# A change to a kernel

A Trainium2 kernel in Tile. Each change is traced through the code before it is run; then its result is given, and at the end why.

## The inputs

From the reference program:

~~~python
D_MODEL = 1024
BATCH = 1
SEQ = 512
DEPTH = 2
CTX_LEN = 256
GRID_W = 64
N_MIXERS = 3
N_MOD = 9
MACARON_WEIGHT = 0.5
D_FF = 256 * ((8 * D_MODEL // 3 + 255) // 256)
NORM_EPS = 1e-6
ROPE_THETA = 10000.0
Q_BLOCK = 128
DA_HEAD_DIM = 64
DA_HEADS = D_MODEL // (2 * DA_HEAD_DIM)
DA_WIDTH = DA_HEADS * 2 * DA_HEAD_DIM
HG_KEY = 128
HG_VAL = 128
HG_HEADS = D_MODEL // HG_VAL
HG_KW = HG_HEADS * HG_KEY
HG_VW = HG_HEADS * HG_VAL
HG_CHUNK = 64
GQA_HEAD_DIM = 128
GQA_Q_HEADS = D_MODEL // GQA_HEAD_DIM
GQA_KV_HEADS = GQA_Q_HEADS // 4
GQA_GROUP = GQA_Q_HEADS // GQA_KV_HEADS
GQA_Q_W = GQA_Q_HEADS * GQA_HEAD_DIM
GQA_KV_W = GQA_KV_HEADS * GQA_HEAD_DIM
N_DA = (DEPTH + N_MIXERS - 1) // N_MIXERS
N_HG = (DEPTH + N_MIXERS - 2) // N_MIXERS
N_GQA = (DEPTH + N_MIXERS - 3) // N_MIXERS
kernel_name = "hybrid_interleaved_dit_block"
_drawn_inputs = setup_inputs
def setup_inputs(seed: int = 0) -> dict:
    key = jax.random.key(seed)
    ks = jax.random.split(key, 24)
    def nrm(k, shape, scale):
        return scale * jax.random.normal(k, shape, jnp.float32)
    def gain(k, shape):
        return 1.0 + 0.02 * jax.random.normal(k, shape, jnp.float32)
    return {
        "x": nrm(ks[0], (BATCH, SEQ, D_MODEL), 1.0),
        "c": nrm(ks[1], (BATCH, D_MODEL), 1.0),
        "ctx": nrm(ks[2], (BATCH, CTX_LEN, D_MODEL), 1.0),
        "c_ctx": nrm(ks[3], (D_MODEL,), 1.0),
        "w_mod": nrm(ks[4], (DEPTH, D_MODEL, N_MOD * D_MODEL), 0.5 * D_MODEL ** -0.5),
        "b_mod": nrm(ks[5], (DEPTH, N_MOD * D_MODEL), 0.01),
        "norm_g": gain(ks[6], (DEPTH, 6, D_MODEL)),
        "ffn_w_in": nrm(ks[7], (DEPTH, 2, D_MODEL, 2 * D_FF), D_MODEL ** -0.5),
        "ffn_w_out": nrm(ks[8], (DEPTH, 2, D_FF, D_MODEL), D_FF ** -0.5),
        "da_w_qkv": nrm(ks[9], (N_DA, D_MODEL, 3 * DA_WIDTH), D_MODEL ** -0.5),
        "da_lambda": nrm(ks[10], (N_DA, 4, DA_HEAD_DIM), 0.1),
        "da_subln": gain(ks[11], (N_DA, 2 * DA_HEAD_DIM)),
        "da_w_o": nrm(ks[12], (N_DA, DA_WIDTH, D_MODEL), DA_WIDTH ** -0.5),
        "hg_w_in": nrm(ks[13], (N_HG, D_MODEL, 3 * HG_KW + 2 * HG_VW), D_MODEL ** -0.5),
        "hg_lower_bound": nrm(ks[14], (2, DEPTH, HG_KW), 0.5),
        "hg_norm": gain(ks[15], (N_HG, HG_VAL)),
        "hg_w_o": nrm(ks[16], (N_HG, HG_VW, D_MODEL), HG_VW ** -0.5),
        "gqa_w_qkv": nrm(ks[17], (N_GQA, D_MODEL, GQA_Q_W + 2 * GQA_KV_W), D_MODEL ** -0.5),
        "gqa_q_norm": gain(ks[18], (N_GQA, GQA_HEAD_DIM)),
        "gqa_k_norm": gain(ks[19], (N_GQA, GQA_HEAD_DIM)),
        "gqa_w_o": nrm(ks[20], (N_GQA, GQA_Q_W, D_MODEL), GQA_Q_W ** -0.5),
    }
def setup_inputs(seed=0):
    import zlib
    import numpy as np
    out = dict(_drawn_inputs(seed))
    spreads = {}
    factors = {'norm_g': 3.425, 'da_subln': 7.79, 'hg_lower_bound': 5.276, 'hg_norm': 8.0}
    for name, (base, spread) in spreads.items():
        noise = np.random.default_rng([zlib.crc32(name.encode()), seed]).standard_normal(out[name].shape)
        drawn = base * np.exp(spread * noise) if base else spread * noise
        out[name] = jnp.asarray(drawn.astype(out[name].dtype))
    for name, factor in factors.items():
        out[name] = (out[name] * factor).astype(out[name].dtype)
    return out
~~~

## The kernel

This version passes the check below. Parts that the changes do not touch are left out, as marked.

~~~python
import bisect
import math
from contextlib import ExitStack
from functools import partial
from itertools import chain
import concourse.bass as bass
import concourse.tile as tile
from concourse import mybir
from concourse._compat import with_exitstack
F32 = mybir.dt.float32
F32R = mybir.dt.float32r
U32 = mybir.dt.uint32
AF = mybir.ActivationFunctionType
ALU = mybir.AluOpType
AX = mybir.AxisListType
PSUM = bass.MemoryType.PSUM
DRAM = bass.MemoryType.DRAM
P = 128
D = 1024
KC = D // P
NLAT = 512
NCTX = 256
NTOK = NLAT + NCTX
LT = NLAT // P
CT = NCTX // P
NT = LT + CT
DFF = 2816
FC = DFF // P
EPS = 1e-6
HEADS = 8
TAIL = 5
NPAIR = HEADS // 2
LAM_INIT = 0.8 - 0.6 * math.exp(-0.3 * 0)
GROUPS = [(0, 1), (1, 3), (4, 3), (7, 3), (10, 3), (13, 3), (16, 3), (19, 3)]
# ... lines 35 to 60 left out
):
    nc = tc.nc
    ctx.enter_context(tc.manual_schedule())
    def pool(name, bufs=1, space=None, side=None):
        kw = {}
        if space is not None:
            kw["space"] = space
        if side is not None:
            kw["side"] = side
        return tc.tile_pool(name=name, bufs=bufs, reuse_waits="tile", **kw)
    dram = ctx.enter_context(tc.tile_pool(name="dram", bufs=1, space=DRAM))
    per = ctx.enter_context(pool("per"))
    rawp = ctx.enter_context(pool("rawp", 3))
    hlp = ctx.enter_context(pool("hlp", 3))
    sm = ctx.enter_context(pool("sm", 4))
    cur = {}
    def tmp(shape, dtype=F32):
        return cur["tmp"].tile(shape, dtype, tag="tmp", name="tmp")
# ... lines 79 to 81 left out
    def ps_mm(shape):
        return mmp.tile(shape, F32, tag="mm", name="mm")
    def ps_tp(shape):
        return tpp.tile(shape, F32, tag="tp", name="tp")
    def ps_gv(shape):
        return gvp.tile(shape, F32, tag="gv", name="gv")
    x_d = dram.tile([NT, P, D], F32, name="x_d")
    gg_d = [dram.tile([2, D], F32, name=f"gg_d{i}") for i in range(6)]
    on_d = [[dram.tile([P, NTOK], F32, name=f"on_d{l}_{h}") for h in range(HEADS)] for l in range(2)]
    st_d = {
        (p, w): dram.tile([4, 2, 2, 32, NTOK], F32, name=f"st_d{p}{w}") for p in range(NPAIR) for w in "qk"
    }
    ident = per.tile([P, P], F32, name="ident")
    ones = per.tile([P, 1], F32, name="ones")
    epsc = per.tile([P, 1], F32, name="epsc")
    halfc = per.tile([P, 1], F32, name="halfc")
    cs = per.tile([P, KC, 2], F32, name="cs")
    pick = per.tile([P, 2, 32], F32, name="pick")
    bm = per.tile([P, 2, 9, KC], F32, name="bm")
    ng = per.tile([P, 2, 6, KC], F32, name="ng")
    modF = per.tile([P, 2, 9, KC, 2], F32, name="modF")
    Af = per.tile([P, 6, KC, 2], F32, name="Af")
    GGf = per.tile([P, 6, 2, KC], F32, name="GGf")
    craw = sm.tile([P, KC, 2], F32, name="craw", bufs=1)
# ... lines 106 to 113 left out
    class Jobs:
        def __init__(self):
            self.jobs = []
            self.pos = {}
            self.loaded = 0
            self.done = 0
            self.raws = {}
            self.res = {}
            self.limit = 0
            self.load_limit = 1 << 30
            self.gates = {}
            self.open = {True}
            self.units = []
        def add(self, key, src, shape, use, gate=None, unit=False):
            self.pos[key] = len(self.jobs)
            if gate is not None:
                self.gates[len(self.jobs)] = gate
            if unit:
                self.units.append(len(self.jobs))
            self.jobs.append((key, src, shape, use))
        def load_to(self, n):
            while self.loaded < min(n, len(self.jobs), self.load_limit):
                key, src, shape, _ = self.jobs[self.loaded]
                r = rawp.tile(shape, F32, tag="raw", name="raw")
                nc.sync.dma_start(out=r, in_=src)
                self.raws[self.loaded] = r
                self.loaded += 1
        def upto(self, n):
            n = min(n, self.limit, len(self.jobs))
            while self.done < n and self.gates.get(self.done, True) in self.open:
                self.load_to(self.done + 1)
                key, _, _, use = self.jobs[self.done]
                self.res[key] = use(self.raws.pop(self.done))
                self.done += 1
                self.load_to(self.done + 3)
        def look(self, key, ahead):
            j = bisect.bisect_right(self.units, self.pos[key]) + ahead - 1
            self.upto(self.units[min(j, len(self.units) - 1)] + 1)
        def need(self, key, ahead=0):
            self.upto(self.pos[key] + 1)
            if ahead:
                self.look(key, ahead)
            return self.res.pop(key)
    J = Jobs()
    def split(dst_hi, dst_lo, src):
        nc.scalar.copy(out=dst_hi, in_=src)
        nc.vector.tensor_tensor(out=dst_lo, in0=src, in1=dst_hi.bitcast(F32), op=ALU.subtract)
    def conv_unit(raw):
        n = raw.shape
        hl = hlp.tile([P, 2] + list(n[1:]), F32R, tag="hl", name="hl")
        split(hl[:, 0], hl[:, 1], raw)
        return hl
    def conv_wo(raw):
        hl = cur["wo"].tile([P, 2, D], F32R, tag="wo", name="wo")
        split(hl[:, 0], hl[:, 1], raw)
        return hl
    def conv_on(l, h):
        def use(raw):
            n = NTOK if l == 0 else NLAT
            o = cur["oT"][:, h] if h < TAIL else cur["fp"].tile([P, 2, NTOK], F32R, tag="a", name="oa", bufs=3)
            split(o[:, 0, :n], o[:, 1, :n], raw)
            return o
        return use
    class Mods:
        def __init__(self):
            self.steps = iter(())
            self.left = 0
            self.loaded = []
            self.queue = []
            self.now = 0
            self.credit = 0.0
            self.busy = False
            self.g = None
# ... lines 187 to 201 left out
        def load(self):
            if self.todo:
# ... lines 204 to 206 left out
                r = pl.tile([P, D], F32, tag=tag, name="mw", bufs={"mr": 2, "a": 3, "wo": 3}[tag])
# ... lines 208 to 231 left out
        def chunks(self):
            for (l, part) in self.parts:
                nm = 1 if l == 1 and part >= 5 else 2
                for h in range(2):
                    while self.busy:
                        yield False
                    acc = cur["fp"].tile([P, 2, 512], F32, tag="acc", name="acc", bufs=1)
# ... lines 239 to 256 left out
        def after(self, n, fn):
            self.queue.append((self.now + n, fn))
# ... lines 259 to 278 left out
        def evac(self, g):
            self.ge = tmp([P, 256])
            nc.vector.tensor_copy(self.ge, g[:, 0:256])
# ... lines 282 to 305 left out
        def gains(self, g, si):
            nc.tensor.transpose(g[0:16, 0:128], GGf[:, si].rearrange("p m c -> p (m c)"), ident)
            gt = sm.tile([16, P], F32, tag="gt", name="gt", bufs=1)
            nc.vector.tensor_copy(gt, g[0:16, 0:128])
            nc.gpsimd.dma_start(out=gg_d[si].rearrange("m (c p) -> (m c) p", p=P), in_=gt)
            self.g = None
        def pace(self, slots):
            self.credit = min(self.credit + self.left / max(slots, 1), 2.5)
            self.burst = 1
            while self.credit >= 1.0 and next(self.steps, False):
                self.credit -= 1.0
                self.burst += 1
        def due(self):
            self.now += 1
            ready = [f for n, f in self.queue if n <= self.now]
            self.queue = [e for e in self.queue if e[0] > self.now]
            for f in ready:
                f()
    M = Mods()
    def load_gg(si):
        g = []
        for m in range(2):
            g.append(cur["mr"].tile([P, D], F32, tag="mr", name="gg"))
            nc.gpsimd.dma_start(out=g[m], in_=gg_d[si][m:m + 1, :].to_broadcast([P, D]))
        return g
    def rstd_of(src, halves=False):
        junk = tmp([P, D])
        ms = sm.tile([P, 1], F32, tag="ms", name="ms")
        parts = [slice(0, 512), slice(512, D)] if halves else [slice(0, D)]
        for i, sl in enumerate(parts):
            acc = ms if i == 0 else sm.tile([P, 1], F32, tag="ms2", name="ms2", bufs=2)
# ... lines 337 to 339 left out
        r = sm.tile([P, 1], F32, tag="rs", name="rs")
        nc.gpsimd.tensor_tensor(out=r, in0=ms, in1=epsc, op=ALU.add)
        nc.gpsimd.tensor_tensor(out=r, in0=r, in1=halfc, op=ALU.pow)
        return r
    class Ticker:
        def __init__(self):
            self.gen = None
            self.acc = 0.0
            self.every = 1.0
            self.now = 0.0
            self.due = []
        def later(self, delay, fn):
            self.due.append((self.now + delay, fn))
            self.due.sort(key=lambda e: e[0])
        def __call__(self, cost):
            self.now += cost
            while self.due and self.due[0][0] <= self.now:
                self.due.pop(0)[1]()
            self.acc += cost
            while self.acc >= self.every:
                self.acc -= self.every
                if self.gen is not None and next(self.gen, self) is self:
                    self.gen = None
        def finish(self):
            while self.due:
                self.due.pop(0)[1]()
            if self.gen is not None:
                for _ in self.gen:
                    pass
            self.gen = None
    class Events:
        def __init__(self, events, scale=1):
            self.events = sorted(((i * scale, f) for i, f in events), key=lambda e: e[0])
            self.n = 0
        def __call__(self, cost=None):
            self.n += 1
            while self.events and (cost is None or self.events[0][0] <= self.n):
                self.events.pop(0)[1]()
    class Boundary:
        def __init__(self, si, y, xt, gg, nxt, nt, last=False, spill=False):
            self.si, self.y, self.xt, self.gg, self.nxt, self.nt = si, y, xt, gg, nxt, nt
            self.last, self.spill = last, spill
            self.r = {}
            self.r2 = {}
            self.yg = {}
            self.hT = None
            self.units = 0
            self.rest = {}
            self.look = {}
        def stage_a(self, t):
            y = self.y
            self.r[t] = rstd_of(y[:, t], self.last and t == self.nt - 1)
            self.yg[t] = tmp([P, D])
            nc.vector.tensor_tensor(out=self.yg[t], in0=y[:, t], in1=self.gg[0 if t < LT else 1], op=ALU.mult)
        def stage_b(self, t):
            yg, xt = self.yg[t], self.xt
            halves = self.last and t == self.nt - 1
            for sl in [slice(0, 512), slice(512, D)] if halves else [slice(0, D)]:
                nc.vector.scalar_tensor_tensor(
                    out=xt[:, t, sl], in0=yg[:, sl], scalar=self.r[t], in1=xt[:, t, sl], op0=ALU.mult, op1=ALU.add)
                if self.last:
                    nc.sync.dma_start(out=out[t * P:(t + 1) * P, sl], in_=xt[:, t, sl])
        def stage_n(self, t):
            self.r2[t] = rstd_of(self.xt[:, t])
            if self.spill:
                nc.scalar.dma_start(out=x_d[t], in_=self.xt[:, t])
        def stage_c(self, t):
            nc.scalar.activation(out=self.y[:, t], in_=self.xt[:, t], func=AF.Copy, scale=self.r2[t])
        def tail(self, emit_tile, extra={}):
            n = self.nt
            A, Bs, N, C = self.stage_a, self.stage_b, self.stage_n, self.stage_c
            for t in range(n):
                end = t == n - 1
                ev = list(extra.get(t, ()))
                if t >= 1:
                    ev.append((3, lambda t=t: A(t - 1)))
                if t >= 2:
                    ev.append((1, lambda t=t: Bs(t - 2)))
                if t >= 2 and not self.last:
                    ev.append((7, lambda t=t: N(t - 2)))
                if t >= 3 and not self.last and not (end and n == NT):
                    ev.append((2, lambda t=t: C(t - 3)))
                if end and n == LT and not self.last:
                    ev.append((8, lambda: Bs(n - 2)))
                if end and n == NT:
                    ev += [(0, lambda: self.advance(1)), (5, lambda: self.advance(2))]
                emit_tile(t, Events(ev, 2 if end and self.last else 1), end and self.last)
            if self.last:
                Bs(n - 2)
                A(n - 1)
                Bs(n - 1)
            elif n == NT:
                self.advance(3)
                Bs(4)
                C(2)
                C(3)
                A(5)
                self.rest = {1: [(N, 4), (Bs, 5)], 2: [(C, 4)], 3: [(N, 5)], 4: [(C, 5)]}
            else:
                C(1)
                N(2)
                self.advance(1)
                A(3)
                self.advance(2)
                C(2)
                self.rest = {-1: [(Bs, 3)], 0: [(N, 3)], 1: [(C, 3)]}
        def advance(self, n):
            if self.hT is None:
                self.hT = new_hT()
            hT = self.hT
            l, s = divmod(self.nxt, 3)
            while self.units < min(n, 2 * self.nt):
                b, k2 = divmod(self.units, 4)
                self.units += 1
# ... lines 454 to 470 left out
        def stream(self, mm):
            self.advance(2)
            self.flush(-1)
            for j in range(2 * self.nt):
                self.advance(j + self.look.get(j, 3))
                mm(j // 4, (2 * (j % 4), 2 * (j % 4) + 1))
                self.flush(j)
        def flush(self, j):
            for f, t in self.rest.get(j, ()):
                f(t)
    def new_hT():
        return per.tile([P, KC, 2, NTOK], F32R, tag="hT", name="hT")
    PASSES = ((0, 0), (0, 1), (1, 0))
    def mm_k(ps_ap, w, mv, k, nk=KC):
        for i, (a, b) in enumerate(PASSES):
            nc.tensor.matmul(
                out=ps_ap, lhsT=w[a], rhs=mv[b],
                start=(k == 0 and i == 0), stop=(k == nk - 1 and i == 2))
    def proj_banks(blocks, tick=None):
        for k in range(KC):
            for i, (u, v) in enumerate(PASSES):
                for w, ps, hT, a, b in blocks:
                    nc.tensor.matmul(out=ps, lhsT=w[:, u, k], rhs=hT[:, k, v, a:b],
                                     start=(k == 0 and i == 0), stop=(k == KC - 1 and i == 2))
            if tick:
                tick(3 * sum(e[4] - e[3] for e in blocks) / 2400.0)
    def proj(w, hT, pt, a, b, tick=None):
        for k in range(KC):
            mm_k(pt, (w[:, 0, k], w[:, 1, k]), (hT[:, k, 0, a:b], hT[:, k, 1, a:b]), k)
            if tick:
                tick(3 * (b - a) / 2400.0)
    limits = {}
    def unit_src(ap, k=KC):
        return ap.rearrange("p (k f) -> p k f", k=k)
    def add_ffn(l, i):
        for c in range(FC):
            for gu in range(2):
                J.add(("w", l, i, c, gu), unit_src(w_in[l, i, c, gu]), [P, KC, P], conv_unit, unit=True)
            J.add(("wo", l, i, c), w_out[l, i, c * P:(c + 1) * P, :], [P, D], conv_wo,
                  gate=(l, i, [c0 for c0, n in GROUPS if c0 <= c < c0 + n][0]))
        limits["ffn", l, i] = len(J.jobs) + 3
    add_ffn(0, 0)
    for p in range(NPAIR):
        for w in range(2):
            for ab in range(2):
                J.add(("dqk", p, w, ab), unit_src(da_qk[p, w, ab]), [P, KC, P], conv_unit, unit=True)
        for kh in range(2):
            J.add(("dv", p, kh), unit_src(da_v[p, kh], 4), [P, 4, 256], conv_unit, unit=True)
    def add_o(l, tag, wsrc):
        n = NTOK if l == 0 else NLAT
        def on(h):
            J.add((tag + "on", h), on_d[l][h][:, :n], [P, n], conv_on(l, h))
        def wo(h):
            J.add((tag + "wo", h), wsrc[h * P:(h + 1) * P, :], [P, D], conv_unit if h < TAIL else conv_wo, unit=h < TAIL)
        for h in range(TAIL):
            on(h)
            wo(h)
        limits[tag + "o"] = len(J.jobs)
        for h in range(TAIL, HEADS):
            wo(h)
        for h in range(TAIL, HEADS):
            on(h)
    limits["da"] = len(J.jobs)
    add_o(0, "d", da_wo)
    limits["dao2"] = len(J.jobs) + 3
    add_ffn(0, 1)
    add_ffn(1, 0)
    for h in range(HEADS):
        if h % 2 == 0:
            for kh in range(2):
                J.add(("hi", h // 2, kh), unit_src(hg_i[h // 2, kh], 4), [P, 4, 256], conv_unit, unit=True)
        for kd in range(4):
            J.add(("hw", h, kd), unit_src(hg_w[h, kd]), [P, KC, P], conv_unit, unit=True)
    limits["hg"] = len(J.jobs)
    add_o(1, "h", hg_wo)
    limits["hgo2"] = len(J.jobs) + 3
    add_ffn(1, 1)
    def out_tile(t, aT, wos, y, firstg, tick=None, small=False):
        n = len(aT)
        po = None if small else ps_mm([P, D])
        for half in ((0,), (1,)) if small else ((0, 1),):
            if small:
                po = ps_tp([P, 512])
            for ci in range(n):
                for pi, (u, v) in enumerate(PASSES):
                    for hh in half:
                        nc.tensor.matmul(
                            out=po if small else po[:, hh * 512:(hh + 1) * 512],
                            lhsT=aT[ci][:, u, t * P:(t + 1) * P],
                            rhs=wos[ci][:, v, hh * 512:(hh + 1) * 512],
                            start=(ci == 0 and pi == 0), stop=(ci == n - 1 and pi == 2))
                    if tick:
                        tick(0.214 * len(half))
            if isinstance(tick, Events) and half[-1] == 1:
                tick()
            sl = slice(half[0] * 512, (half[-1] + 1) * 512)
            dst = y[:, t, sl]
            src = po if small else po[:, sl]
            if firstg and small:
                nc.scalar.copy(out=dst, in_=src)
            elif firstg:
                nc.vector.tensor_copy(dst, src)
            else:
                nc.vector.tensor_tensor(out=dst, in0=dst, in1=src, op=ALU.add)
    def ffn(l, i, fp, xt, B0, nt, nxt, mods, last=False, spill=False):
        si = 3 * l + 2 * i
        width = nt * P
        y = None
        gg = None
        pend = None
        hT = None
        slots = 2 * FC - 5
        def halves(ap):
            return ap.rearrange("p (b c) -> p b c", b=2)[:, :, 0:NTOK // 2]
        def chunk(w, ps):
            if nt == LT:
                proj(w, hT, ps, 0, NLAT)
            else:
                proj_banks([(w, ps[:, b], hT, 384 * b, 384 * b + 384) for b in range(2)])
        def flat(ap, like):
            return ap[:, :width].rearrange("p (b c) -> p b c", b=2) if len(like.shape) == 3 else ap[:, :width]
        J.open.add((l, i, 0))
        for gi, (c0, gn) in enumerate(GROUPS):
            aT = []
            wos = []
            for c in range(c0, c0 + gn):
                pg = ps_mm([P, D])
                pu = None
                pgv = pg[:, :width] if c == 0 or nt == LT else halves(pg)
                if c == 0:
                    pu = ps_mm([P, D])
                    wg = J.need(("w", l, i, c, 0))
                    ws = []
                    def fetch(_):
                        ws.append(J.need(("w", l, i, c, 1)))
                    if B0.gg is None:
                        B0.rest[-1] = [(fetch, 0)]
                    else:
                        fetch(0)
                    def part(w, ps, b, ks):
                        sl = slice(256 * b, 256 * b + 256)
                        for k in ks:
                            mm_k(ps[:, sl], (w[:, 0, k], w[:, 1, k]), (B0.hT[:, k, 0, sl], B0.hT[:, k, 1, sl]), k)
                    late = []
                    def mm(b, ks):
                        part(wg, pg, b, ks)
                        if late:
                            part(ws[0], pu, *late.pop())
                        late.append((b, ks))
                        if b == 1 and ks[0] == 0 and mods:
                            M.start(mods, [(cur["mr"], "mr")] * 2)
                        if b == nt // 2 - 1 and ks[0] == 4:
                            J.look(("w", l, i, c, 1), 1)
# ... lines 624 to 652 left out
                a = fp.tile([P, 2, NTOK], F32R, tag="a", name="a", bufs=3)
                split(a[:, 0, :width], a[:, 1, :width], sg[:, :width])
                if c == FC - 2:
                    assert not M.left
                    gg = load_gg(si)
                aT.append(a)
                wos.append(J.need(("wo", l, i, c)))
            pend = (aT, wos, gi == 0)
        assert not M.queue
        J.upto(limits["ffn", l, i])
        B = Boundary(si, y, xt, gg, nxt, nt, last, spill)
        B.tail(lambda t, T, small: out_tile(t, aT, wos, y, False, T, small))
        return B
    def open_ffn(st, i):
        cur["tmp"] = st.enter_context(pool(f"tmp{i}", 4))
        cur["mr"] = st.enter_context(pool(f"mr{i}", 2))
        cur["wo"] = st.enter_context(pool(f"wo{i}", 3))
        cur["fp"] = st.enter_context(pool(f"ffn{i}"))
        return cur["fp"]
    def y_tile():
        return cur["y"].tile([P, NT, D], F32, tag="y", name="y")
    with ExitStack() as st:
        cur["y"] = st.enter_context(pool("y0", 1, side="right"))
        fp = open_ffn(st, 0)
        y0 = y_tile()
        xt = fp.tile([P, NT, D], F32, tag="x", name="xt")
        B0 = Boundary(None, y0, xt, None, 0, NT)
        def load_x(t):
            src = x[t * P:(t + 1) * P, :] if t < LT else xc[(t - LT) * P:(t - LT + 1) * P, :]
            nc.sync.dma_start(out=xt[:, t], in_=src)
# ... lines 683 to 688 left out
        N_, C_ = B0.stage_n, B0.stage_c
        for t in range(2):
            load_x(t)
            N_(t)
            C_(t)
        M.start([(0, 0), (0, 1)], [(cur["mr"], "mr")] * 2 + [(fp, "a")] * 3 + [(cur["wo"], "wo")] * 3, wide)
        J.limit = limits["ffn", 0, 0]
        J.load_to(2)
        for t in range(2, NT):
# ... lines 698 to 700 left out
        B = ffn(0, 0, fp, xt, B0, NT, 1, [(0, q) for q in range(2, 8)], spill=True)
        first = (ps_mm([P, D]), ps_mm([P, D]))
        wu = [J.need(("dqk", 0, 0, ab)) for ab in range(2)]
        def part(ab, b, ks):
            sl = slice(256 * b, 256 * b + 256)
            for k in ks:
                mm_k(first[ab][:, sl], (wu[ab][:, 0, k], wu[ab][:, 1, k]), (B.hT[:, k, 0, sl], B.hT[:, k, 1, sl]), k)
        late = []
        def mm_first(b, ks):
            part(0, b, ks)
            if late:
                part(1, *late.pop())
            late.append((b, ks))
        B.stream(mm_first)
        part(1, *late.pop())
        hT = B.hT
    def o_groups(tag, groups, ykey, nt, tick):
        y = cur[ykey]
        got = {}
        def fetch(h):
            got[h] = (J.need((tag + "on", h)), J.need((tag + "wo", h)))
        for h in groups[0]:
            fetch(h)
        for gi, hs in enumerate(groups):
            aT = [got[h][0] for h in hs]
            wos = [got[h][1] for h in hs]
            nxt = list(groups[gi + 1]) if gi + 1 < len(groups) else []
            room = 3 - len(hs)
            for t in range(nt):
                out_tile(t, aT, wos, y, gi == 0, tick, True)
                if nxt and room and t % 2 == 0:
                    fetch(nxt.pop(0))
                    room -= 1
                if t == nt - 1:
                    for h in nxt:
                        fetch(h)
                yield
    lamN = per.tile([P, 1], F32, name="lamN")
    sub8 = per.tile([P, 1], F32, name="sub8")
    lbv = per.tile([P, 2, HEADS], F32, name="lbv")
    oml = per.tile([P, 2, HEADS], F32, name="oml")
    hgn = per.tile([P, 1], F32, name="hgn")
    y_st = ExitStack()
    with ExitStack() as st:
        dp = st.enter_context(pool("da"))
        pst = ExitStack()
        pp = pst.enter_context(pool("dproj"))
        J.limit = limits["da"]
        J.load_limit = limits["do"]
        CSt = pp.tile([P, 2, NLAT], F32, name="CSt")
        nc.sync.dma_start(out=CSt, in_=rope_cs)
        lp = pp.tile([P, 4, 64], F32, tag="rt", name="lp", bufs=2)
# ... lines 753 to 755 left out
        lb = pp.tile([P, 2, 2, HEADS], F32, tag="rt", name="lb", bufs=2)
        nc.sync.dma_start(out=lb, in_=hg_lb)
        lq = sm.tile([P, 2, 64], F32, tag="gt", name="lq", bufs=1)
        lv = lp.rearrange("p (a two) b -> p a two b", two=2)
        nc.vector.tensor_tensor(out=lq, in0=lv[:, :, 0], in1=lv[:, :, 1], op=ALU.mult)
        ls = sm.tile([P, 2], F32, tag="ls", name="ls", bufs=1)
        nc.vector.reduce_sum(out=ls, in_=lq, axis=AX.X)
        le = sm.tile([P, 2], F32, tag="le", name="le", bufs=1)
# ... lines 764 to 767 left out
        lm = sm.tile([P, 2, HEADS], F32, tag="lm", name="lm", bufs=1)
# ... lines 769 to 780 left out
        def load_stack(p, hh):
            st_ = dp.tile([P, 5, NTOK], F32R, tag="stk", name="stk", bufs=2)
            q, k = st_d[p, "q"], st_d[p, "k"]
            def ld(half, c, src):
                nc.sync.dma_start(out=st_[64 * half:64 * half + 64, c].bitcast(F32),
                                  in_=src.rearrange("a i t -> (a i) t"))
# ... lines 787 to 797 left out
        def work():
            if fin and next(fin[0], 1) == 1:
                fin.pop(0)
        def drain():
            J.load_limit = 1 << 30
            J.load_to(J.done + 3)
            while fin:
                work()
                yield
                yield
        def attn(p, vh):
# ... lines 809 to 812 left out
            def scores_softmax(hh, t, between):
                n = NTOK if t < LT else NCTX
                st_ = stk[p, hh]
                if t == 0:
                    s0s[hh] = sm.tile([P, NT], F32, tag="s0", name="s0", bufs=3)
                s1 = sm.tile([P, 1], F32, tag="s1", name="s1")
# ... lines 819 to 830 left out
                for m in range(2):
                    nm = sm.tile([P, 1], F32, tag="nm", name="nm")
# ... lines 833 to 836 left out
                for m in range(2):
                    pt = dp.tile([P, NTOK], F32, tag=f"p{m}", name="pt", bufs=2 - m)
# ... lines 839 to 843 left out
            def combine(hh, t):
                pts, s1, n = state[hh, t]
                rc = sm.tile([P, 1], F32, tag="rc", name="rc")
                nc.vector.reciprocal(out=rc, in_=s1)
                c1 = sm.tile([P, 1], F32, tag="c1", name="c1")
                nc.vector.scalar_tensor_tensor(out=c1, in0=rc, scalar=s0s[hh][:, t:t + 1], in1=lamN, op0=ALU.mult, op1=ALU.mult)
                nc.vector.scalar_tensor_tensor(
                    out=pts[0][:, :n], in0=pts[1][:, :n], scalar=c1, in1=pts[0][:, :n], op0=ALU.mult, op1=ALU.add)
            def transp(hh, t):
                pts, _, n = state.pop((hh, t))
                nk = n // P
                if t % 2 == 0:
                    aTs[hh, t // 2] = dp.tile([P, NT, 2, 256], F32R, tag="aT", name="aT", bufs=2)
# ... lines 857 to 867 left out
                def lo():
                    for o, i0, i1 in parts:
                        nc.vector.tensor_tensor(out=o, in0=i0, in1=i1, op=ALU.subtract)
                return lo
            ofs = {}
            def av(hh, b):
                aT = aTs.pop((hh, b))
                ot = gv[:, 0]
                ks = list(range(NT)) if b < 2 else [LT, LT + 1]
                for n_, kk in enumerate(ks):
                    for i_, (u, v) in enumerate(PASSES):
                        nc.tensor.matmul(
                            out=ot, lhsT=vh[hh][:, kk, u], rhs=aT[:, n_, v],
                            start=(n_ == 0 and i_ == 0), stop=(n_ == len(ks) - 1 and i_ == 2))
                if b == 0:
                    ofs[hh] = dp.tile([P, NTOK], F32, tag="of", name="of", bufs=2)
                nc.scalar.copy(out=ofs[hh][:, b * 256:b * 256 + 256], in_=ot)
            def finish(hh):
                of = ofs.pop(hh)
                s0 = s0s.pop(hh)
                r = sm.tile([P, NT], F32, tag="r2", name="r2", bufs=2)
                e = sm.tile([P, NT], F32, tag="e2", name="e2", bufs=2)
                nc.vector.scalar_tensor_tensor(out=e, in0=s0, scalar=EPS, in1=s0, op0=ALU.mult, op1=ALU.mult)
                sq = dp.tile([P, NTOK], F32, tag="sq", name="sq", bufs=1)
# ... lines 892 to 912 left out
                def between():
                    return transp(h1, t1) if idx else (lambda: None)
# ... lines 915 to 933 left out
        def need_spread(key, ahead):
            u = J.need(key)
            for i in range(ahead):
                if T.gen is None:
                    T.later(1.0 + 3.0 * i, lambda i=i: J.look(key, i + 1))
                else:
                    splits.append(lambda i=i: J.look(key, i + 1))
            return u
# ... lines 942 to 945 left out
        T = Ticker()
        for p in range(NPAIR):
            T.every = 45.5 / 42
            for wi, w in enumerate("qk"):
                ab_t = None
                qs = 0.125 if w == "q" else 1.0
                for ab in range(2):
                    if p == 0 and wi == 0:
                        if ab_t is None:
                            ab_t = pp.tile([P, 2, NTOK], F32, tag="ab", name="ab_t")
                        nc.scalar.activation(out=ab_t[:, ab], in_=first[ab][:, 0:NTOK], func=AF.Copy, scale=qs)
                        continue
                    u = need_spread(("dqk", p, wi, ab), 2)
                    for (a0, a1) in ((0, NLAT), (NLAT, NTOK)):
                        pl = ps_tp([P, 512])
                        proj(u, hT, pl[:, 0:a1 - a0], a0, a1, T)
                        if ab_t is None:
                            ab_t = pp.tile([P, 2, NTOK], F32, tag="ab", name="ab_t")
                        nc.scalar.activation(out=ab_t[:, ab, a0:a1], in_=pl[:, 0:a1 - a0], func=AF.Copy, scale=qs)
                hl = pp.tile([P, 2, 2, NTOK], F32R, tag="qkhl", name="qkhl")
                def rotated(ab, t1, hl=hl):
                    split(hl[:, 0, ab, 0:NLAT], hl[:, 1, ab, 0:NLAT], t1)
                def stored(ab_t=ab_t, hl=hl, w=w, p=p):
                    split(hl[:, 0, :, NLAT:], hl[:, 1, :, NLAT:], ab_t[:, :, NLAT:])
                    for j in range(4):
                        nc.sync.dma_start(out=st_d[p, w][j].rearrange("v a i t -> i (v a) t"),
                                          in_=hl[32 * j:32 * j + 32].rearrange("p v a t -> p (v a) t").bitcast(F32))
                    if w == "k":
                        load_stack(p, 0)
                def rotate(ab, ab_t=ab_t):
                    t1 = pp.tile([P, NLAT], F32, tag="rt", name="t1", bufs=2)
                    t2 = pp.tile([P, NLAT], F32, tag="rt", name="t2", bufs=2)
                    nc.gpsimd.tensor_tensor(out=t1, in0=ab_t[:, 0, 0:NLAT], in1=CSt[:, ab], op=ALU.mult)
                    nc.gpsimd.tensor_tensor(out=t2, in0=ab_t[:, 1, 0:NLAT], in1=CSt[:, 1 - ab], op=ALU.mult)
                    nc.gpsimd.tensor_tensor(out=t1, in0=t1, in1=t2, op=ALU.subtract if ab == 0 else ALU.add)
                    return t1
                def first_half(t1, hl=hl, rotate=rotate, rotated=rotated):
                    rotated(0, t1, hl)
                    t1 = rotate(1)
                    def second_half(hl=hl, rotated=rotated, stored=stored):
                        rotated(1, t1, hl)
                        stored()
                    T.later(2.5, second_half)
                t1 = rotate(0)
                T.later(2.4, lambda t1=t1, f=first_half: f(t1))
            vh = [dp.tile([P, NT, 2, P], F32R, tag="vh", name="vh", bufs=3) for _ in range(2)]
            wv = [J.need(("dv", p, 0)), need_spread(("dv", p, 1), 1)]
            for t2_ in range(NT // 2):
                pv = ps_tp([P, 2, 256])
                for tt in range(2):
                    t = 2 * t2_ + tt
                    for k in range(KC):
                        wk = wv[k // 4][:, :, k % 4]
                        for i_, (a, b) in enumerate(PASSES):
                            nc.tensor.matmul(out=pv[:, tt], lhsT=hT[:, k, a, t * P:(t + 1) * P], rhs=wk[:, b],
                                             start=(k == 0 and i_ == 0), stop=(k == KC - 1 and i_ == 2))
                        T(0.32)
                for hh in range(2):
# ... lines 1004 to 1009 left out
        pst.close()
        cur["y"] = y_st.enter_context(pool("y1", 1, side="right"))
        y = y_tile()
        cur["yo"] = y
        cur["oT"] = new_hT()
        J.limit = limits["do"]
        T.every = 41.0 / 56
        outs = o_groups("d", [(0,), (1, 2), (3, 4)], "yo", NT, T)
        while T.gen is not None and next(outs, outs) is not outs:
            pass
        T.finish()
    def mixer_tail(l, tag, si, nt, nxt, fp, xp, outs):
        J.load_limit = 1 << 30
        J.limit = limits[("da", "hg")[l] + "o2"]
        wos = []
        for h in range(TAIL, HEADS):
            wos.append(J.need((tag + "wo", h)))
            next(outs, None)
        for _ in outs:
            pass
        aT = [J.need((tag + "on", h)) for h in range(TAIL, HEADS)]
        gg = load_gg(si)
        for t in range(nt):
            nc.sync.dma_start(out=xp[:, t], in_=x_d[t])
        B = Boundary(si, cur["yo"], xp, gg, nxt, nt)
        first = J.pos["w", l, 1, 0, 0]
        extra = {1: [(5, lambda: J.upto(first + 1))], 2: [(5, lambda: J.upto(first + 2))]}
        B.tail(lambda t, T, small: out_tile(t, aT, wos, cur["yo"], False, T, small), extra)
        return B
    with ExitStack() as st:
        fp = open_ffn(st, 1)
        xp = fp.tile([P, NT, D], F32, tag="x", name="xp")
        B = mixer_tail(0, "d", 1, NT, 2, fp, xp, outs)
        J.limit = limits["ffn", 0, 1]
        B = ffn(0, 1, fp, xp, B, NT, 3, [(0, 8)] + [(1, q) for q in range(0, 3)])
        J.limit = limits["ffn", 1, 0]
        B = ffn(1, 0, fp, xp, B, NT, 4, [(1, q) for q in range(3, 9)], spill=True)
        vfirst = (ps_mm([P, 4, 256]), ps_mm([P, 4, 256]))
        wv = [J.need(("hi", 0, 0)), J.need(("hi", 0, 1))]
        def part(j, b, ks):
            t = 2 * b + j
            for k in ks:
                mm_k(vfirst[j][:, b], (B.hT[:, k, 0, t * P:(t + 1) * P], B.hT[:, k, 1, t * P:(t + 1) * P]),
                     (wv[k // 4][:, 0, k % 4], wv[k // 4][:, 1, k % 4]), k)
# ... lines 1054 to 1058 left out
    with ExitStack() as st:
        hp = st.enter_context(pool("hg"))
        J.limit = limits["hg"]
        J.load_limit = limits["ho"]
        mk = hp.tile([P, 7, P], U32, name="mk")
        nc.sync.dma_start(out=mk, in_=lmask)
        def blk(ap, L):
            return ap.rearrange("p (n two l) -> p n two l", two=2, l=L)
        def scan(h, F, Kt, qv, gs, v2):
            hh = h % 2
            Qt = hp.tile([P, 2, NLAT], F32, tag="Qt", name="Qt", bufs=1)
            kd = hp.tile([P, NLAT], F32, tag="kd", name="kd", bufs=1)
            for d in range(2):
                nc.vector.tensor_tensor(out=Qt[:, d], in0=qv, in1=F[:, d, 0:NLAT], op=ALU.mult)
            nc.vector.tensor_tensor(out=kd, in0=Kt[:, 0, 0:NLAT], in1=Kt[:, 1, 0:NLAT], op=ALU.add)
            diag = hp.tile([P, LT, P], F32, tag="att", name="att", bufs=1)
            packs = {}
            def pack(lev):
                L = 1 << (lev - 1)
                Kp = hp.tile([P, NLAT], F32, tag="Kp", name="Kp", bufs=2)
                Qp = hp.tile([P, NLAT], F32, tag="Qp", name="Qp", bufs=2)
                for d in range(2):
                    nc.scalar.copy(out=blk(Kp, L)[:, :, d], in_=blk(Kt[:, d, 0:NLAT], L)[:, :, d])
                    nc.scalar.copy(out=blk(Qp, L)[:, :, 1 - d], in_=blk(Qt[:, d], L)[:, :, 1 - d])
                packs[lev] = (Kp, Qp)
            Ts = [F]
            def muls(lev):
                L = 1 << (lev - 1)
                T = Ts[-1]
# ... lines 1088 to 1098 left out
                Tn = hp.tile([P, 2, nk], F32, tag=f"T{lev % 2}", name="Tn", bufs=1)
                Tv = T.rearrange("p d (n two) -> p d n two", two=2)
                nc.vector.tensor_tensor(out=Tn, in0=Tv[:, :, :, 0], in1=Tv[:, :, :, 1], op=ALU.mult)
                Ts.append(Tn)
            pack(1)
            yield
# ... lines 1105 to 1122 left out
            kt_ = hp.tile([P, 10, P], F32, tag="kt_", name="kt_", bufs=1)
            S = hp.tile([P, 2, LT, P], F32, tag="S", name="S", bufs=1)
            walk = [(LT, LT + 1, 0, 1, 2), (LT + 1, LT, 3, 2, 1)]
            seq = [(d, i) for i in range(5) for d in range(2)]
            for b in (range(0, 8), range(8, 10)):
                pa = ps_mm([P, len(b), P])
                for n in b:
                    d, i = seq[n]
                    s = walk[d][i]
                    nc.tensor.transpose(pa[:, n - b[0]], Kt[:, d, s * P:(s + 1) * P], ident)
                for n0 in range(0, len(b), 4):
                    n1 = min(n0 + 4, len(b))
                    nc.scalar.copy(out=kt_[:, b[0] + n0:b[0] + n1], in_=pa[:, n0:n1])
                yield
            for b in (range(0, 8), range(8, 10)):
                pa = ps_mm([P, len(b), P])
                for n in b:
                    d, i = seq[n]
# ... lines 1141 to 1156 left out
            for t in (0, 3, 1, 2):
                sl = slice(t * P, (t + 1) * P)
                nc.tensor.matmul(out=ot[:, sl], lhsT=v2[:, t, hh * P:(hh + 1) * P], rhs=diag[:, t], start=True, stop=False)
                nc.tensor.matmul(out=ot[:, sl], lhsT=S[:, 0, t], rhs=Qt[:, 0, sl], start=False, stop=False)
                nc.tensor.matmul(out=ot[:, sl], lhsT=S[:, 1, LT - 1 - t], rhs=Qt[:, 1, sl], start=False, stop=True)
            of = hp.tile([P, NLAT], F32, tag="of", name="of", bufs=1)
            nc.scalar.copy(out=of, in_=ot)
            sq = hp.tile([P, NLAT], F32, tag="sq", name="sq", bufs=1)
            nc.scalar.activation(out=sq, in_=of, func=AF.Square)
            yield
            if h == HEADS - 1:
                J.load_limit = 1 << 30
                J.load_to(J.done + 3)
# ... lines 1170 to 1172 left out
            r = sm.tile([P, LT], F32, tag="r4", name="r4")
# ... lines 1174 to 1176 left out
            yield
            nb_ = ps_gv([P, 512])
            for j in range(LT):
                nc.tensor.matmul(out=nb_[:, j * P:(j + 1) * P], lhsT=r[:, j:j + 1].to_broadcast([P, P]), rhs=ident,
                                 start=True, stop=True)
            nc.vector.scalar_tensor_tensor(out=of, in0=of, scalar=hgn, in1=nb_, op0=ALU.mult, op1=ALU.mult)
            nc.vector.tensor_tensor(out=of, in0=of, in1=gs, op=ALU.mult)
            nc.gpsimd.dma_start(out=on_d[1][h][:, 0:NLAT], in_=of)
            yield
        T = Ticker()
        v2 = None
        for h in range(HEADS):
            T.every = (29.0 + (15 if h % 2 == 0 else 0)) / 17
            if h % 2 == 0:
                v2n = hp.tile([P, NT, 256], F32, tag="v2", name="v2", bufs=2)
                if h == 0:
                    for j in range(2):
                        nc.scalar.copy(out=v2n.rearrange("p (b j) n -> p j b n", j=2)[:, j], in_=vfirst[j][:, 0:3])
                else:
                    wv = [J.need(("hi", h // 2, 0), 1), J.need(("hi", h // 2, 1), 1)]
                    for t2_ in range(NT // 2):
                        pv = ps_tp([P, 2, 256])
                        for tt in range(2):
                            t = 2 * t2_ + tt
                            for k in range(KC):
                                wk = wv[k // 4][:, :, k % 4]
                                for i_, (a, b) in enumerate(PASSES):
                                    nc.tensor.matmul(out=pv[:, tt], lhsT=hT[:, k, a, t * P:(t + 1) * P], rhs=wk[:, b],
                                                     start=(k == 0 and i_ == 0), stop=(k == KC - 1 and i_ == 2))
                                T(0.32)
                        nc.scalar.copy(out=v2n[:, 2 * t2_:2 * t2_ + 2], in_=pv)
            F = hp.tile([P, 2, NTOK], F32, tag="F", name="F", bufs=2)
            Kt = hp.tile([P, 2, NTOK], F32, tag="Kt", name="Kt", bufs=2)
            qv = hp.tile([P, NLAT], F32, tag="qv", name="qv", bufs=2)
            gs = hp.tile([P, NLAT], F32, tag="gs", name="gs", bufs=2)
            for kd_ in range(4):
                u = J.need(("hw", h, kd_), 2)
                pl = ps_tp([P, 512])
                if kd_ < 2:
                    pc = ps_tp([P, 512])
                    proj_banks(((u, pl[:, 0:384], hT, 0, 384), (u, pc[:, 0:384], hT, 384, NTOK)), T)
                    nc.scalar.activation(out=F[:, kd_, 0:384], in_=pl[:, 0:384], func=AF.Sigmoid)
                    nc.scalar.activation(out=F[:, kd_, 384:], in_=pc[:, 0:384], func=AF.Sigmoid)
                    nc.vector.tensor_scalar(out=F[:, kd_], in0=F[:, kd_], scalar1=oml[:, kd_, h:h + 1],
                                            scalar2=lbv[:, kd_, h:h + 1], op0=ALU.mult, op1=ALU.add)
                    nc.vector.tensor_scalar(out=Kt[:, kd_], in0=F[:, kd_], scalar1=-1.0, scalar2=1.0,
                                            op0=ALU.mult, op1=ALU.add)
                else:
                    proj(u, hT, pl, 0, NLAT, T)
                    dst = qv if kd_ == 2 else gs
                    nc.scalar.activation(out=dst, in_=pl, func=AF.Sigmoid)
                    nc.vector.tensor_tensor(out=dst, in0=dst, in1=pl, op=ALU.mult)
# ... lines 1229 to 1231 left out
            T.gen = scan(h, F, Kt, qv, gs, v2)
        cur["y"] = y_st.enter_context(pool("y2", 1, side="right"))
        cur["yo"] = y_tile()
        cur["oT"] = new_hT()
        J.limit = limits["ho"]
        T.every = 0.8
        outs = o_groups("h", [(0,), (1, 2), (3, 4)], "yo", LT, T)
        while T.gen is not None and next(outs, outs) is not outs:
            pass
        T.finish()
    with ExitStack() as st:
        fp = open_ffn(st, 2)
        xp = fp.tile([P, NT, D], F32, tag="x", name="xp")
        B = mixer_tail(1, "h", 4, LT, 5, fp, xp, outs)
        J.limit = limits["ffn", 1, 1]
        ffn(1, 1, fp, xp, B, LT, None, [], last=True)
    y_st.close()
def _layout(inputs):
# ... lines 1250 to 1267 left out
    a["da_wo"] = f["da_w_o"][0]
    hw = f["hg_w_in"][0].reshape(KC, P, 5, HEADS, P)
    a["hg_w"] = hw[:, :, [1, 2, 0, 4]].transpose(3, 2, 1, 0, 4).reshape(HEADS, 4, P, KC * P)
    a["hg_i"] = (hw[:, :, 3].reshape(2, 4, P, NPAIR, 256).transpose(3, 0, 2, 1, 4).reshape(NPAIR, 2, P, 1024))
    a["hg_lb"] = f["hg_lower_bound"].reshape(2, 2, HEADS, P).transpose(3, 0, 1, 2)
    a["hg_ng"] = f["hg_norm"].reshape(P, 1)
    a["hg_wo"] = f["hg_w_o"][0]
# ... lines 1275 to 1277 left out
    col = np.tile(np.arange(64, dtype=np.float32), NLAT // 64)
    ang = np.concatenate([r[:, None] * inv, col[:, None] * inv], axis=-1).astype(np.float32)
    co = np.tile(np.cos(ang.astype(np.float64)).astype(np.float32).T, (4, 1))
    si = np.tile(np.sin(ang.astype(np.float64)).astype(np.float32).T, (4, 1))
# ... lines 1282 to 1289 left out
_INS = ["x", "xc", "cT", "w_mod", "bmT", "ngT", "w_in", "w_out", "da_qk", "da_v", "da_lam", "da_sub", "da_wo",
        "hg_w", "hg_i", "hg_lb", "hg_ng", "hg_wo", "rope_cs", "eye", "lmask"]
def kernel(**inputs):
# ... lines 1293 to 1300 left out
    for name in _INS:
        arr = lay[name]
        arrays[f"in_{name}_dram"] = arr
        args.append(nc.dram_tensor(f"in_{name}_dram", arr.shape, _mybir.dt.from_np(arr.dtype), kind="ExternalInput").ap())
    o = nc.dram_tensor("out_0_dram", (NLAT, D), _mybir.dt.from_np(_np.dtype("float32")), kind="ExternalOutput").ap()
# ... lines 1306 to 1310 left out
~~~

## The check

Each version is built for the chip and then run in the instruction-level simulator with its race detector on. The run must end, and the outputs must be finite and agree with the reference within bounds. A version can fail by a data race, a semaphore race, a deadlock, NaN or inf, wrong values, a read of memory that it has not written, or a refusal by the build. The simulator fills memory that was never written with NaN and refuses most reads of bytes that still belong to an earlier tile. Tile gives a tile its slot at its first write; tiles of one tag take their slots in the order in which the code first writes them, while other ready work may be reordered; a deadlock over slots is found when the kernel is built.

## Change 1, to the kernel above

~~~diff
--- before.py
+++ after.py
@@ -405,6 +405,27 @@
                 nc.scalar.dma_start(out=x_d[t], in_=self.xt[:, t])
         def stage_c(self, t):
             nc.scalar.activation(out=self.y[:, t], in_=self.xt[:, t], func=AF.Copy, scale=self.r2[t])
+        def tail_short(self, emit_tile, more, extra):
+            A, Bs, N, C, adv = self.stage_a, self.stage_b, self.stage_n, self.stage_c, self.advance
+            emit_tile(0, Events(()), False)
+            emit_tile(1, Events(extra[1] + [(3, lambda: A(0))]), False)
+            A(1)
+            Bs(0)
+            more()
+            N(0)
+            Bs(1)
+            more()
+            C(0)
+            N(1)
+            emit_tile(2, Events(extra[2] + [(3, lambda: C(1)), (9, lambda: adv(1))]), False)
+            emit_tile(3, Events([(1, lambda: adv(2)), (3, lambda: A(2)), (4, lambda: adv(3)), (7, lambda: adv(4)),
+                                 (8, lambda: Bs(2))]), False)
+            A(3)
+            N(2)
+            Bs(3)
+            C(2)
+            N(3)
+            C(3)
         def tail(self, emit_tile, extra={}):
             n = self.nt
             A, Bs, N, C = self.stage_a, self.stage_b, self.stage_n, self.stage_c
@@ -522,14 +543,21 @@
             J.add((tag + "on", h), on_d[l][h][:, :n], [P, n], conv_on(l, h))
         def wo(h):
             J.add((tag + "wo", h), wsrc[h * P:(h + 1) * P, :], [P, D], conv_unit if h < TAIL else conv_wo, unit=h < TAIL)
-        for h in range(TAIL):
+        if l == 0:
+            for h in range(TAIL):
+                on(h)
+                wo(h)
+            limits[tag + "o"] = len(J.jobs)
+            for h in range(TAIL, HEADS):
+                wo(h)
+            for h in range(TAIL, HEADS):
+                on(h)
+            return
+        for h in range(HEADS):
+            wo(h)
             on(h)
-            wo(h)
-        limits[tag + "o"] = len(J.jobs)
-        for h in range(TAIL, HEADS):
-            wo(h)
-        for h in range(TAIL, HEADS):
-            on(h)
+            if h == TAIL - 1:
+                limits[tag + "o"] = len(J.jobs)
     limits["da"] = len(J.jobs)
     add_o(0, "d", da_wo)
     limits["dao2"] = len(J.jobs) + 3
@@ -539,7 +567,7 @@
         if h % 2 == 0:
             for kh in range(2):
                 J.add(("hi", h // 2, kh), unit_src(hg_i[h // 2, kh], 4), [P, 4, 256], conv_unit, unit=True)
-        for kd in range(4):
+        for kd in (0, 2, 1, 3):
             J.add(("hw", h, kd), unit_src(hg_w[h, kd]), [P, KC, P], conv_unit, unit=True)
     limits["hg"] = len(J.jobs)
     add_o(1, "h", hg_wo)
@@ -719,6 +747,7 @@
         got = {}
         def fetch(h):
             got[h] = (J.need((tag + "on", h)), J.need((tag + "wo", h)))
+        cur["left"] = len(groups) * nt
         for h in groups[0]:
             fetch(h)
         for gi, hs in enumerate(groups):
@@ -734,6 +763,7 @@
                 if t == nt - 1:
                     for h in nxt:
                         fetch(h)
+                cur["left"] -= 1
                 yield
     lamN = per.tile([P, 1], F32, name="lamN")
     sub8 = per.tile([P, 1], F32, name="sub8")
@@ -1022,17 +1052,31 @@
         J.load_limit = 1 << 30
         J.limit = limits[("da", "hg")[l] + "o2"]
         wos = []
-        for h in range(TAIL, HEADS):
-            wos.append(J.need((tag + "wo", h)))
-            next(outs, None)
-        for _ in outs:
-            pass
-        aT = [J.need((tag + "on", h)) for h in range(TAIL, HEADS)]
+        aT = []
+        if l == 0:
+            for h in range(TAIL, HEADS):
+                wos.append(J.need((tag + "wo", h)))
+                next(outs, None)
+            for _ in outs:
+                pass
+            aT = [J.need((tag + "on", h)) for h in range(TAIL, HEADS)]
+        else:
+            for h in range(TAIL, HEADS):
+                while h == HEADS - 1 and cur["left"] > 2:
+                    next(outs)
+                wos.append(J.need((tag + "wo", h)))
+                if cur["left"] > 2:
+                    next(outs)
+                aT.append(J.need((tag + "on", h)))
         gg = load_gg(si)
         for t in range(nt):
             nc.sync.dma_start(out=xp[:, t], in_=x_d[t])
         B = Boundary(si, cur["yo"], xp, gg, nxt, nt)
         first = J.pos["w", l, 1, 0, 0]
+        if l == 1:
+            B.tail_short(lambda t, T, small: out_tile(t, aT, wos, cur["yo"], False, T, small), lambda: next(outs, None),
+                         {1: [(6, lambda: J.upto(first + 1))], 2: [(5, lambda: J.upto(first + 2))]})
+            return B
         extra = {1: [(5, lambda: J.upto(first + 1))], 2: [(5, lambda: J.upto(first + 2))]}
         B.tail(lambda t, T, small: out_tile(t, aT, wos, cur["yo"], False, T, small), extra)
         return B
@@ -1186,7 +1230,9 @@
         T = Ticker()
         v2 = None
         for h in range(HEADS):
-            T.every = (29.0 + (15 if h % 2 == 0 else 0)) / 17
+            T.every = (26.0 + (15 if h % 2 == 0 else 0)) / 17
+            if h == HEADS - 1:
+                J.limit += 1
             if h % 2 == 0:
                 v2n = hp.tile([P, NT, 256], F32, tag="v2", name="v2", bufs=2)
                 if h == 0:
@@ -1209,7 +1255,7 @@
             Kt = hp.tile([P, 2, NTOK], F32, tag="Kt", name="Kt", bufs=2)
             qv = hp.tile([P, NLAT], F32, tag="qv", name="qv", bufs=2)
             gs = hp.tile([P, NLAT], F32, tag="gs", name="gs", bufs=2)
-            for kd_ in range(4):
+            for kd_ in (0, 2, 1, 3):
                 u = J.need(("hw", h, kd_), 2)
                 pl = ps_tp([P, 512])
                 if kd_ < 2:
~~~

### Trace

1. Hunks, in order.
 - `tail_short`: new tail for four token tiles. It touches `y`, `xt`, tags `tmp`, `rs`, `ms`, PSUM tags `mm` and `tp`, and `hT`.
 - `add_o`: l=0 is unchanged. l=1 becomes wo0,on0,…,wo4,on4, then limit "ho", then wo5,on5,wo6,on6,wo7,on7.
 - `hw` jobs are added in order 0,2,1,3.
 - `o_groups`: a counter `cur["left"]`.
 - `mixer_tail`: for l=1, a new interleaving of `need` and `next(outs)`, then `tail_short`.
 - Head loop: `T.every` 29→26 in the numerator, `J.limit += 1` at head 7, and `for kd_ in (0, 2, 1, 3)`.

2. Stages in `tail_short`. Each stage needs its inputs emitted first.
 - `A(0)` is at count 3 of tile 1, after tile 0's evacuation. `A(1)` follows tile 1. `Bs(0)`, `N(0)`, `Bs(1)`, `C(0)`, `N(1)` then have `r`, `yg` and `r2` in place.
 - `C(1)` is at count 3 of tile 2.
 - Tile 3: `A(2)` at 3, `Bs(2)` at 8. Then A3, N2, Bs3, C2, N3, C3.
 - One non-small tile makes 3·3 = 9 ticks, and the final `tick()` flushes the rest, so `adv(1)` at 9 fires.
 - `extra[1] + [...]` joins two lists, and `Events` sorts by number only. No name is missing.

3. Question: does `advance` read an unnormalised tile? `divmod(self.units, 4)` gives b=0 for units 0..3. `adv(1)`..`adv(4)` stay in b=0, which covers tiles 0 and 1. C(0) and C(1) precede `adv(1)`. Units 4..7 come only in `stream`, after C(3). The body of `advance` is partly left out; its unit numbers are printed. `rest` stays `{}`, so `flush` repeats nothing, and `B0.gg` is set, so `fetch(0)` runs.

4. Slots of `tmp` (4).
 - A0 takes 1,2; A1 takes 3,4 (yg1 in slot 4). N0's junk takes 1, and N1's comes after Bs(0) read yg0.
 - A2's two tiles come after Bs(1) read yg1.
 - The tiles of A3, N2 and N3 come after Bs(2) read yg2.
 - `rs` (4): r0, r1, r2[0], r2[1], then r[2] over r0 (used), r[3] over r1 (used), r2[2] over r2[0] after C(0), r2[3] over r2[1] after C(1).
 
 Every reuse follows the last reader.

5. Question: do the two outstanding `outs` tiles clash with the tail on `y`? The mixer stops with at most `left` = 2, which leaves t=2 and t=3 of group (3,4). Tail tiles 0 and 1 add to `y[:, 0]` and `y[:, 1]`, already complete for that group. Both `more()` calls come before `emit_tile(2, ...)`. The sum order per tile is unchanged.

6. `hl` ring (3) in the tail. wo0,wo1,wo2 take slots 0,1,2; wo3 takes 0; wo4 takes 1. `J.upto(first + 1)` in tile 1 takes slot 2, where wo2 is finished. `J.upto(first + 2)` takes slot 0 (wo3), in tile 2, after both `more()` calls. That order closes it. `wo` and `a` each hold three tiles for heads 5..7.

7. DRAM reads of `on_d[1][h]`. Could a load be issued before head h's store?
 - Before release, `load_limit` = "ho" admits heads 0..4 only. At head 7 `done` reaches at most hg+1, so loads reach index hg+3 = on1, stored long before.
 - After release inside scan 7, `done` ≤ ho, so loads cover wo5, on5, wo6. Head 5's store is earlier.
 - on6 (ho+3) and on7 (ho+5) wait for the raised limit in `mixer_tail`, after `T.finish()`.
 
 Raw tiles outstanding never exceed three.

8. `J.limit += 1` lets wo0 be converted, not on0, so `cur["oT"]` is not touched before `new_hT()`. In `need(("hw", 7, 1), 2)` the ring holds hw1, hw3, wo0; wo0 takes the slot of hw2, whose projection is already emitted. `fetch(0)` asks for on0 first; `upto` passes wo0, whose result stays in `res` until popped.

9. `hw` order. Jobs and consumers both use 0,2,1,3, and `dst = qv if kd_ == 2 else gs` and `F[:, kd_]` go by number. `pl` and `pc` are evacuated in the same trip. Both directions of `F` and `Kt` are written before `scan`.

10. Question: how many `outs` tiles are emitted before `mixer_tail`? `need(wo5)` passes wo4, which takes wo1's `hl` slot. Group (1,2) is finished by then only if `left` is ≤ 4.
 - Cost per small tile is 6·0.214 = 1.284 for group 0, 2.568 after. Seven tiles end at 12.84, eight at 15.41.
 - The ticker's residue matters. Heads cost 25.6 (odd, and head 0) or 40.96. Old residue after head 7 is about 0.17. New, through 1.48, 1.08, 1.04, 0.64, 0.60, 0.20, 0.16, it is about 1.29.
 - With n calls needed to exhaust scan 7, the loop ends at cost 0.8n − 0.17 (old) or 0.8n − 1.29 (new).
 - For `left` ≤ 4 the old version needs n ≥ 17. The new one gives 12.31 at n = 17, so seven tiles and `left` = 5, where wo4 would wait on wo1's later reader. At n = 18 it gives 13.11, so eight tiles and `left` = 4.

11. The yields of `scan` are partly left out, as are the lines before `T.gen = scan(...)`, so n is not settled by print. For n from 18 to 20 `left` is 4, and larger n only lowers it. With `left` = 4 the mixer takes one tile each at h=5 and h=6, reaches 2, and the two `more()` calls finish the generator, an exact fit. No printed line establishes n = 17.

12. `cur["left"]` is written at the first `next(outs)`, which happens because `T.gen` was just set. With `left` > 2 a plain `next(outs)` cannot run off the end. Each decrement precedes its `yield`, so the count is true on return.

13. Weighing. Job order, DRAM stores before loads, ring reuse and stage order all close. The riskiest new access is the read of wo3 and wo4 by the postponed `more()` tiles while `hl` advances; it is closed by `J.upto(first + 2)` sitting in tile 2, behind both calls. The open point is the ticker count of step 10, which would leave `left` = 5 at n = 17. The forecast is a pass, with that reserve.

Verdict before the run: it passes the check (chance of passing: 71 in 100).

### Result

The version passed the check. It also gave the right result on a Trainium2 chip.

## Why change 1 passed

A near version deadlocked:

~~~text
DeadlockException: Deadlock detected!
Tile hl_21755 (needed by I-21756, InstTensorCopy from kernel.py::159) is waiting for a slot of tag 'hl' (without tag= or offset=, a tile's tag is its name) of pool 'hlp' (bufs=3); all of that tag's slots are held by hl_21502, hl_21614, hl_21718.
Tile tp_21805 (needed by I-21806, InstMatmult from kernel.py::585) is waiting for a slot of tag 'tp' (without tag= or offset=, a tile's tag is its name) of pool 'ps_tp' (bufs=3); all of that tag's slots are held by tp_21774, tp_21782, tp_21797.
[cut]
~~~

From that version to this one:

~~~diff
--- before.py
+++ after.py
@@ -408,5 +408,5 @@
         def tail_short(self, emit_tile, more, extra):
             A, Bs, N, C, adv = self.stage_a, self.stage_b, self.stage_n, self.stage_c, self.advance
-            emit_tile(0, Events(extra[0]), False)
+            emit_tile(0, Events(()), False)
             emit_tile(1, Events(extra[1] + [(3, lambda: A(0))]), False)
             A(1)
@@ -418,5 +418,5 @@
             C(0)
             N(1)
-            emit_tile(2, Events([(3, lambda: C(1)), (9, lambda: adv(1))]), False)
+            emit_tile(2, Events(extra[2] + [(3, lambda: C(1)), (9, lambda: adv(1))]), False)
             emit_tile(3, Events([(1, lambda: adv(2)), (3, lambda: A(2)), (4, lambda: adv(3)), (7, lambda: adv(4)),
                                  (8, lambda: Bs(2))]), False)
@@ -1076,5 +1076,5 @@
         if l == 1:
             B.tail_short(lambda t, T, small: out_tile(t, aT, wos, cur["yo"], False, T, small), lambda: next(outs, None),
-                         {0: [(5, lambda: J.upto(first + 1))], 1: [(7, lambda: J.upto(first + 2))]})
+                         {1: [(6, lambda: J.upto(first + 1))], 2: [(5, lambda: J.upto(first + 2))]})
             return B
         extra = {1: [(5, lambda: J.upto(first + 1))], 2: [(5, lambda: J.upto(first + 2))]}
~~~

The easiest place to break is the `hl` ring of three while two group (3,4) tiles are postponed to `more()`. With wo3 and wo4 in two slots, the third can take job `first`, but the conversion after it needs wo3's slot. This version puts that conversion in tile 2, `2: [(5, lambda: J.upto(first + 2))]`, behind both `more()` calls. wo3's last reader is then already emitted.

The near version had `1: [(7, lambda: J.upto(first + 2))]`, in tile 1, ahead of both calls. Its message shows hl_21755, needed by an `InstTensorCopy`, waiting while hl_21502, hl_21614 and hl_21718 hold the tag: likely wo3, wo4 and the first FFN unit. The second line fits as well. Two `more()` tiles need four `tp` tiles, one per half, and three are held. Their evacuating adds likely sit behind the conversion's `ALU.subtract` on the Vector queue, so the fourth, tp_21805, gets no slot and wo3's remaining matmuls never issue.

The rule: when no other slot of the tag can come free, a tile whose first write stands ahead of the old tenant's last reader in code order waits for that reader, and under `tc.manual_schedule()`, as here, this deadlocks if the reader itself waits on work queued behind that write. It comes from the slot statement under the check and from the message. Moving job `first` from tile 0 to tile 1 was probably not needed; not run alone.

The trace in hindsight. The forecast was right. Step 6 decided it: slots 0,1,2,0,1 for wo0..wo4, then 2 and 0, with the last taken only after both `more()` calls. Step 13 names the same access and line. Recounted: head costs 25.6 and 40.96, residues 0.17 and 1.29, seven tiles at 12.84 and eight at 15.41, loads to hg+3, the `rs` ring. Steps 10 and 11 rested on left-out `scan` yields; n = 17 would leave `left` = 5. Step 3 rested partly on the unseen body of `advance`.

To carry over. When output tiles are postponed past the point where later weights are converted into the same ring, list the ring's tenants and check that every conversion stands behind the last postponed reader of the tile whose slot it takes.
